# A change to a kernel

A Trainium2 kernel in raw Bass. Each change is traced through the code before it is run; then its result is given, and at the end why.

## The inputs

From the reference program:

~~~python
D_MODEL = 1024
BATCH = 1
SEQ = 256
DEPTH = 1
DEC_BATCH = 1
DEC_SEQ = 512
PAST_LEN = 128
RET_HEADS = 8
RET_DK = 64
RET_DV = 64
RET_WIDTH = RET_HEADS * RET_DV
RET_CHUNK = 128
ROPE_BASE = 10000.0
HG_HEADS = 4
HG_DK = 128
HG_DV = 128
HG_KDIM = HG_HEADS * HG_DK
HG_WIDTH = HG_HEADS * HG_DV
HG_CHUNK = 64
HG_SUB = 8
D_FF = 2816
CONV_W = 3
EPS = 1e-6
IN_SPLITS = (RET_HEADS * RET_DK, RET_HEADS * RET_DK, RET_WIDTH, RET_WIDTH,
             HG_KDIM, HG_KDIM, HG_KDIM, HG_WIDTH, HG_WIDTH, D_MODEL, D_MODEL)
D_IN = 2 * RET_HEADS * RET_DK + 2 * RET_WIDTH + 3 * HG_KDIM + 2 * HG_WIDTH + 2 * D_MODEL
F32 = jnp.float32
kernel_name = "hybrid_retention_hgrn2_convffn_encoder"
_drawn_inputs = setup_inputs
def setup_inputs(seed: int = 0) -> dict:
    key = jax.random.key(seed)
    ks = jax.random.split(key, 16)
    def dense(k, shape, fan_in):
        return jax.random.normal(k, shape, F32) * fan_in ** -0.5
    def gain(k, shape):
        return 1.0 + 0.02 * jax.random.normal(k, shape, F32)
    return {
        "x_prompt": jax.random.normal(ks[0], (BATCH, SEQ, D_MODEL), F32),
        "x_sample": jax.random.normal(ks[1], (DEC_BATCH, DEC_SEQ, D_MODEL), F32),
        "w_in": dense(ks[2], (DEPTH, D_MODEL, D_IN), D_MODEL),
        "lower_bounds": 0.1 * jax.random.normal(ks[3], (DEPTH + 1, 2, HG_KDIM), F32),
        "w_ret_norm": gain(ks[4], (DEPTH, RET_WIDTH)),
        "w_hg_norm": gain(ks[5], (DEPTH, HG_WIDTH)),
        "w_ret_up": dense(ks[6], (DEPTH, RET_WIDTH, D_MODEL), RET_WIDTH),
        "w_hg_up": dense(ks[7], (DEPTH, HG_WIDTH, D_MODEL), HG_WIDTH),
        "w_out": dense(ks[8], (DEPTH, D_MODEL, D_MODEL), D_MODEL),
        "norm_mix": gain(ks[9], (DEPTH, D_MODEL)),
        "norm_ffn": gain(ks[10], (DEPTH, D_MODEL)),
        "w_ffn_in": dense(ks[11], (DEPTH, D_MODEL, 2 * D_FF), D_MODEL),
        "conv_w": dense(ks[12], (DEPTH, CONV_W, D_FF), CONV_W),
        "conv_b": 0.01 * jax.random.normal(ks[13], (DEPTH, D_FF), F32),
        "w_ffn_down": dense(ks[14], (DEPTH, D_FF, D_MODEL), D_FF),
        "norm_final": gain(ks[15], (D_MODEL,)),
    }
def setup_inputs(seed=0):
    import zlib
    import numpy as np
    out = dict(_drawn_inputs(seed))
    spreads = {}
    factors = {'lower_bounds': 8.0,
     'w_ret_norm': 28.754,
     'w_hg_norm': 27.09,
     'norm_mix': 3.305,
     'norm_ffn': 14.338,
     'conv_b': 39.736,
     'norm_final': 8.191}
    for name, (base, spread) in spreads.items():
        noise = np.random.default_rng([zlib.crc32(name.encode()), seed]).standard_normal(out[name].shape)
        drawn = base * np.exp(spread * noise) if base else spread * noise
        out[name] = jnp.asarray(drawn.astype(out[name].dtype))
    for name, factor in factors.items():
        out[name] = (out[name] * factor).astype(out[name].dtype)
    return out
~~~

## The kernel

This version passes the check below. Parts that the changes do not touch are left out, as marked.

~~~python
from contextlib import ExitStack
import numpy as np
import concourse.bass as bass
from concourse import mybir
ALU = mybir.AluOpType
ACT = mybir.ActivationFunctionType
F32 = mybir.dt.float32
F32R = mybir.dt.float32r
U32 = mybir.dt.uint32
P = 128
D = 1024
KD = D // P
NS, NP = 512, 256
T = NS + NP
NT = T // P
GROUPS = ((0, NS), (NS, NP))
# ... lines 17 to 21 left out
EPS = 1e-6
STRIP = NS + 3 * P
FA = 12
UNIT = 1024
U_MIX = 8
U_HG = U_MIX * HEADS_H
U_UP = U_HG + HEADS_H
U_O0 = U_UP + 3 * KD
# ... lines 30 to 37 left out
LEVELS = [1 << i for i in range(9)]
JOBS = ["hoT", "roT", "diag", 1, 2, 4, "hgT", 8, 16, 32, 64, 128, 256, "hgPV", "rvT"]
MERGED = ["roT", "diag", 1, 2, 4, 8, 16, 32, 64]
MOVED = ["hoT", "hgT", 128, 256, "hgPV", "rvT"]
# ... lines 42 to 46 left out
def jobs_done(hd, job):
    return len(JOBS) * hd + JOBS.index(job) - 1
def merged_to(hd, job):
    return len(MERGED) * hd + MERGED.index(job)
def moved_to(hd, job):
    return len(MOVED) * hd + MOVED.index(job)
def after(eng, sem, value):
    if not isinstance(value, int) or value > 0:
        eng.wait_ge(sem, value)
def at(i):
    return bass.ds(i, 1)
def build(nc, x_s, x_p, units, vec, w_final, ident_d, masks_d, rot_d, strips_d, y_s, y_p):
    with ExitStack() as ctx:
        def sem(name):
            return ctx.enter_context(nc.semaphore(name))
        def persistent(name, shape, dtype=F32):
            return ctx.enter_context(nc.sbuf_tensor(name, shape, dtype))
        def region(*tensors):
            with ExitStack() as phase:
                return [phase.enter_context(nc.sbuf_tensor(n, s, d)) for n, s, d in tensors]
        raw = persistent("raw", [P, 2, UNIT])
        split = persistent("split", [P, 4, 2, UNIT], F32R)
        hn = persistent("hn", [P, 2, KD, T], F32R)
# ... lines 70 to 75 left out
        x_in, xn, y32, junk = region(
            ("x_in", [P, NT, D], F32), ("xn0", [P, 2, D], F32), ("y32_0", [P, 2, D], F32), ("junk0", [P, D], F32))
        (oT, _, rot, masks, rgate, osq, otok, tree_t, tree_q, tree_k, qh, yc, pt, vT, hv, swp,
         sig, qT, kT, rv, strips) = region(
            ("oT", [P, KD, T], F32), ("gap0", [P, 2048], F32), ("rot", [P, 2, T], F32),
            ("masks", [P, 7, P], F32), ("rgate", [P, T], F32), ("osq", [P, 2, T], F32), ("otok", [P, 2, T], F32),
            ("tree_t", [P, 4 * T], F32), ("tree_q", [P, 2, T], F32), ("tree_k", [P, 2, T], F32),
            ("qh", [P, T], F32), ("yc", [P, T], F32), ("pt", [P, 4 * NS + 2 * NP], F32),
            ("vT", [P, T], F32), ("hv", [P, T], F32), ("swp", [P, T], F32),
            ("sig", [P, 2, T], F32), ("qT", [P, T], F32), ("kT", [P, T], F32), ("rv", [P, T], F32),
            ("strips", [P, 2, STRIP], F32))
        *_, gated, _, _, tg = region(
            ("a0", [P, KD, T], F32), ("a1", [P, 2048], F32), ("a2", [P, 2, T], F32), ("a3", [P, 7, P], F32),
            ("a4", [P, T], F32), ("a5", [P, 2, T], F32), ("a6", [P, 2, T], F32),
            ("gated", [P, 2, KD, T], F32R), ("a7", [P, 256], F32), ("a8", [P, 2, T], F32), ("tg", [P, 2, T], F32))
        (merged,) = region(("merged", [P, 2, KD, T], F32R))
        _, h, hxn, hy32, hjunk, wfin = region(
            ("b0", [P, 2 * FA * T], F32), ("h", [P, NT, D], F32), ("hxn", [P, 2, D], F32),
            ("hy32", [P, 2, D], F32), ("hjunk", [P, D], F32), ("wfin", [P, D], F32))
        g, _, cb, gl, g32 = region(
            ("g", [P, 2, FA, T], F32R), ("c0", [P, NT * D], F32), ("cb", [P, T], F32),
            ("gl", [P, T], F32), ("g32", [P, T], F32))
        ps = ctx.enter_context(nc.psum_tensor("ps", [P, 8, 512], F32))
        psf = ps[:].rearrange("p b n -> p (b n)")
# ... lines 100 to 103 left out
        hi_split, lo_split, unit_done = sem("hi_split"), sem("lo_split"), sem("unit_done")
        dfree = [sem("dense0_free"), sem("dense1_free")]
        sq_done, var_done, sd_done, xn_done, tr_done, y_done, yhi_done, ylo_done = (
            sem(n) for n in ("sq_done", "var_done", "sd_done", "xn_done", "tr_done", "y_done", "yhi_done", "ylo_done"))
# ... lines 108 to 110 left out
        rs, rp, rpv, ro = sem("ret_scores"), sem("ret_decayed"), sem("ret_pv"), sem("ret_out")
        qk_done, q_up, k_up, yc_done = sem("qk_done"), sem("q_updated"), sem("k_updated"), sem("yc_done")
        mj, mg, mv = sem("mixer_job"), sem("mixer_merged"), sem("mixer_moved")
        sqh, veps, sdh, normed, ghi, glo = (
            sem(n) for n in ("head_sq", "head_var", "head_sd", "head_normed", "gated_hi", "gated_lo"))
        upf, m32, mhi, mlo = sem("up_free"), sem("merged32"), sem("merged_hi"), sem("merged_lo")
        w_done, h_up = sem("wout_done"), sem("h_updated")
        u_free, v_free, c_done, conv_done, gelu_done, g32_done, g_hi, g_lo = (
            sem(n) for n in ("u_free", "v_free", "centre_done", "conv_done", "gelu_done", "g32_done", "g_hi", "g_lo"))
# ... lines 120 to 122 left out
        def _(sp):
            def load(n, parity):
                after(sp, lo_split, n - 1)
# ... lines 126 to 131 left out
            def mixer_loads(hd):
                for u in range(U_MIX):
                    load(hd * U_MIX + u, u % 2)
                    if u == 5:
                        after(sp, rp, 12 * hd)
# ... lines 137 to 144 left out
            sp.wait_ge(unit_done, U_O0)
            sp.dma_start(h[:, 0:4, :], x_s.rearrange("(t p) d -> p t d", p=P)).then_inc(h_ld, 16)
            sp.dma_start(h[:, 4:6, :], x_p.rearrange("(t p) d -> p t d", p=P)).then_inc(h_ld, 16)
            sp.wait_ge(mlo, KD)
# ... lines 149 to 159 left out
        def _(act):
            act.dma_start(vecs[:], vec).then_inc(vec_ld, 16)
            act.dma_start(ident[:], ident_d).then_inc(vec_ld, 16)
            def split_hi(n, slot):
                after(act, raw_ld[slot % 2], 8 * (n - slot % 2) + 16)
                after(act, unit_done, n - 3)
                act.activation(split[:, slot, 0, :], raw[:, slot % 2, :], ACT.Copy).then_inc(hi_split, 1)
            def square(src, t, base, out):
                act.drain()
                act.activation(out, src, ACT.Square, accum_out=stat[:, 0, t:t + 1]).then_inc(sq_done, 1)
            def sqrt(t, base):
                act.wait_ge(var_done, base + t + 1)
                act.activation(stat[:, 2, t:t + 1], stat[:, 1, t:t + 1], ACT.Sqrt).then_inc(sd_done, 1)
            def norm_hi(t, base, y):
                act.wait_ge(y_done, base + t + 1)
                act.activation(hn[:, 0, :, t * P:(t + 1) * P], y[:, t % 2, :].rearrange("p (k n) -> p k n", k=KD),
                               ACT.Copy).then_inc(yhi_done, 1)
            for t in range(2):
                act.wait_ge(x_ld[t], 16)
                square(x_in[:, t, :], t, 0, junk[:])
            for t in range(NT + 1):
                if t < NT:
                    sqrt(t, 0)
                if t + 2 < NT:
                    act.wait_ge(x_ld[t + 2], 16)
# ... lines 185 to 193 stand in the diff
            act.dma_start(rot[:], rot_d).then_inc(mix_ld, 16)
            act.dma_start(masks[:], masks_d).then_inc(mix_ld, 16)
            act.wait_ge(lb_max, 1)
            act.activation(lbt[:, 0:2, :], lb[:], ACT.Exp).then_inc(lb_exp, 1)
            def dense(u):
                return ps[:, 2 * (u % 2):2 * (u % 2) + 2, :].rearrange("p b n -> p (b n)")[:, 0:T]
            def pair(j):
                return ps[:, 4 + 2 * (j % 2):6 + 2 * (j % 2), :].rearrange("p b n -> p (b n)")
            def sigmoid(n, i, u, frees):
                act.wait_ge(unit_done, n + 1)
                after(act, sc, i - 2)
                ins = act.activation(sig[:, u % 2, :], dense(u), ACT.Sigmoid)
                ins.then_inc(sg, 1)
                return ins
            def free_dense(u):
                act.drain().then_inc(dfree[u % 2], 1)
            def copy_y(hd, level):
                i = level.bit_length() - 1
                act.wait_ge(k_up, 9 * hd + 1 + i)
                act.wait_ge(mj, jobs_done(hd, "diag" if i == 0 else LEVELS[i - 1]))
                act.activation(strided(yc[:], 0, [[2 * level, T // (2 * level)], [level, 2], [1, level]]),
                               facing(tree_k[:], level, 0, T), ACT.Copy).then_inc(yc_done, 1)
            def swap(hd, u, i):
                act.wait_ge(unit_done, U_MIX * hd + u + 1)
                after(act, rot_done, 2 * hd + i)
                for q in range(4):
                    to = (q ^ 1) * 32
                    ins = act.activation(swp[to:to + 32, :], dense(u)[q * 32:q * 32 + 32, :], ACT.Copy)
                ins.then_inc(swap_done, 1)
            def turn_v(hd, u, job_before):
                act.wait_ge(unit_done, U_MIX * hd + u + 1)
                after(act, mj, job_before)
                act.activation(vT[:], dense(u), ACT.Copy).then_inc(vt_done, 1)
                free_dense(u)
            def move(hd, job):
                act.wait_ge(mj, jobs_done(hd, job))
                src = pair(JOBS.index(job))
                if job == "hgT":
                    act.activation(hv[:], src[:, 0:T], ACT.Copy).then_inc(mv, 1)
                elif job == "rvT":
                    act.activation(rv[:], src[:, 0:T], ACT.Copy).then_inc(mv, 1)
                elif job == "hgPV":
                    act.activation(otok[:, 0, :], src[:, 0:T], ACT.Copy).then_inc(mv, 1)
                elif job == "hoT":
                    tile = hd + HEADS_H - 1
                    dst, src, w = (oT[:, tile, :], src[:, 0:T], vecs[:, V_GATE + tile:V_GATE + tile + 1]) if isinstance(hd, int) else (
                        oT[:, at(tile), :], src[:, None, 0:T], vecs[:, bass.ds(V_GATE + tile, 1)])
                    act.activation(dst, src, ACT.Copy, scale=w).then_inc(mv, 1)
                elif job == 128:
                    for off, m in ((P, 0), (NS, 1)):
                        act.activation(strided(pt[:], off, [[2 * NS + 2 * P, 2], [1, P]]),
                                       strided(src, m * P, [[2 * P, 2], [1, P]]), ACT.Copy)
                    act.activation(pt[:, 4 * NS + P:4 * NS + 3 * P], src[:, NS:NS + 2 * P], ACT.Copy).then_inc(mv, 1)
                else:
                    act.activation(strided(pt[:], 2 * P, [[NS, 2], [1, 2 * P]]),
                                   strided(src, 0, [[2 * P, 2], [1, 2 * P]]), ACT.Copy)
                    act.activation(strided(pt[:], 2 * NS, [[NS, 2], [1, 2 * P]]),
                                   strided(src, 4 * P, [[2 * P, 2], [1, 2 * P]]), ACT.Copy).then_inc(mv, 1)
            def ret_out(pr):
                act.wait_ge(rpv, 12 * pr + 12)
# ... lines 254 to 259 left out
            def mixer(hd, first):
                n = U_MIX * hd
                if not first:
                    sigmoid(n - 1, 4 * hd, 7, False)
                split_hi(n + 2, 2)
                sigmoid(n, 4 * hd + 1, 0, True)
                free_dense(0)
                split_hi(n + 3, 3)
                sigmoid(n + 1, 4 * hd + 2, 1, True)
                free_dense(1)
                split_hi(n + 4, 0)
                if not first:
                    ret_out(hd - 1)
                    head_sqrt(hd - 1)
                sigmoid(n + 2, 4 * hd + 3, 2, False)
                split_hi(n + 5, 1)
                if not first:
                    move(hd, "hoT")
                copy_y(hd, 1)
                turn_v(hd, 3, 0 if first else jobs_done(hd - 1, "rvT"))
                copy_y(hd, 2)
# ... lines 281 to 298 stand in the diff
                mixer(hd, False)
            sigmoid(U_HG - 1, 16, 7, False)
            split_hi(U_HG + 2, 2)
            sigmoid(U_HG, 17, 0, False)
            split_hi(U_HG + 3, 3)
            sigmoid(U_HG + 1, 18, 1, False)
            split_hi(U_HG + 4, 0)
            ret_out(PAIRS - 1)
            head_sqrt(PAIRS - 1)
            sigmoid(U_HG + 2, 19, 0, False)
            split_hi(U_HG + 5, 1)
            move(HEADS_H, "hoT")
# ... lines 311 to 318 left out
            with act.Fori(0, 2) as i2:
                for jj in range(4):
                    n = U_UP + 12 * i2 + 3 * jj
                    j = 4 * i2 + jj
                    split_hi(n + 2, (3 * jj + 2) % 4)
                    sigmoid(n, 20 + 2 * j + 1, 0, True)
                    free_dense(0)
                    split_hi(n + 3, (3 * jj + 3) % 4)
                    sigmoid(n + 1, 20 + 2 * j + 2, 1, True)
                    free_dense(1)
                    split_hi(n + 4, (3 * jj + 4) % 4)
                    act.wait_ge(m32, j + 1)
                    act.activation(merged[:, 0, at(j), :], tg[:, None, 0, :], ACT.Copy).then_inc(mhi, 1)
            for n in range(U_O0, U_O1):
                split_hi(n + 2, (n + 2) % 4)
            split_hi(U_O1 + 2, 2)
            split_hi(U_O1 + 3, 3)
            for t in range(NT + 1):
                if t < NT:
                    act.wait_ge(h_up, NT + t + 1)
                    square(h[:, t, :], t, NT, hjunk[:])
# ... lines 340 to 346 stand in the diff
                with act.Fori(0, steps) as i:
                    for ff in range(2):
                        n = u0 + 4 * i + 2 * ff
                        f = f0 + 2 * i + ff
                        split_hi(n + 2, (2 * ff + 2) % 4)
                        act.wait_ge(unit_done, n + 1)
                        act.activation(cb[:], psf[:, 6 * 512:6 * 512 + T], ACT.Identity,
                                       bias=vecs[:, bass.ds(V_CONV + 3 * NF + f, 1)],
                                       scale=vecs[:, bass.ds(V_CONV + NF + f, 1)]).then_inc(c_done, 1)
                        split_hi(n + 3, (2 * ff + 3) % 4)
                        act.wait_ge(conv_done, f + 1)
                        act.activation(gl[:], cb[:], ACT.Gelu_apprx_tanh).then_inc(gelu_done, 1)
                        act.wait_ge(g32_done, f + 1)
                        act.activation(g[:, 0, at(2 * i + ff), :], g32[:, None, :], ACT.Copy).then_inc(g_hi, 1)
            ffn(U_FA, 0, FA // 2)
            for n in range(U_DA, U_FB):
                split_hi(n + 2, (n + 2) % 4)
            act.wait_ge(unit_done, U_FB)
            ffn(U_FB, FA, (NF - FA) // 2)
            for n in range(U_DB, UNITS - 2):
                split_hi(n + 2, (n + 2) % 4)
# ... lines 368 to 372 left out
        def _(dve):
            def split_lo(n, slot):
                after(dve, hi_split, n + 1)
                dve.tensor_tensor(split[:, slot, 1, :], raw[:, slot % 2, :], split[:, slot, 0, :].bitcast(F32),
                                  ALU.subtract).then_inc(lo_split, 1)
            def variance(t, base):
                dve.wait_ge(sq_done, base + t + 1)
                dve.tensor_scalar(stat[:, 1, t:t + 1], stat[:, 0, t:t + 1], 1.0 / D, EPS, ALU.mult,
                                  ALU.add).then_inc(var_done, 1)
            def scale(src, t, base, out):
                dve.wait_ge(sd_done, base + t + 1)
                dve.reciprocal(stat[:, 3, t:t + 1], stat[:, 2, t:t + 1])
                dve.drain()
                if t >= 2:
                    dve.wait_ge(tr_done, base + t - 1)
                dve.tensor_scalar(out[:, t % 2, :], src, stat[:, 3, t:t + 1], None, ALU.mult).then_inc(xn_done, 1)
            def weigh(t, base, col, bank, y):
                dve.wait_ge(tr_done, base + t + 1)
                y = y[:, t % 2, :].rearrange("p (k n) -> p k n", k=KD)
# ... lines 392 to 413 stand in the diff
            dve.drain()
            dve.tensor_tensor(lb[:], lrow, lbt[:, 2:3, :].broadcast_to([P, 2, 8]), ALU.subtract).then_inc(lb_max, 1)
            dve.wait_ge(lb_exp, 1)
            dve.tensor_tensor(lbt[:, 2, :], lbt[:, 0, :], lbt[:, 1, :], ALU.add)
            dve.drain()
            dve.reciprocal(lbt[:, 1, :], lbt[:, 2, :])
            dve.drain()
            dve.tensor_tensor(lb[:, 0, :], lbt[:, 0, :], lbt[:, 1, :], ALU.mult)
            dve.drain()
            dve.tensor_scalar(lb[:, 1, :], lb[:, 0, :], -1.0, 1.0, ALU.mult, ALU.add)
            dve.drain()
            def dense(u):
                return ps[:, 2 * (u % 2):2 * (u % 2) + 2, :].rearrange("p b n -> p (b n)")[:, 0:T]
            def pair(j):
                return ps[:, 4 + 2 * (j % 2):6 + 2 * (j % 2), :].rearrange("p b n -> p (b n)")
            def decay(pr, i):
                a, m = divmod(i, 6)
                dve.wait_ge(rs, 12 * pr + i + 1)
                if i >= 4:
                    dve.wait_ge(rpv, 12 * pr + i - 3)
                width = NS if m < 4 else NP
                c0 = STRIP - NS - P * (m % 4)
                dve.tensor_tensor(pt[:, (i % 4) * NS:(i % 4) * NS + width], ps[:, 4 + i % 2, 0:width],
                                  strips[:, a, c0:c0 + width], ALU.mult).then_inc(rp, 1)
# ... lines 438 to 449 left out
            def head_squares(pr):
                dve.wait_ge(sqh, pr + 1)
                for _, square, c0, c1, _ in groups:
                    dve.tensor_reduce(hstat[:, 2, c0:c1], square, mybir.AxisListType.X, ALU.add)
                dve.drain()
                for _, _, c0, c1, width in groups:
                    ins = dve.tensor_scalar(hstat[:, 0, c0:c1], hstat[:, 2, c0:c1], 1.0 / width, EPS, ALU.mult, ALU.add)
                ins.then_inc(veps, 1)
            def head_norm(pr):
# ... lines 459 to 461 left out
                for out, _, c0, c1, width in groups:
                    dve.tensor_tensor(out, out, hstat[:, 2, c0:c1, None].broadcast_to([P, c1 - c0, width]),
# ... lines 464 to 493 left out
            def update(hd, s):
                i = s.bit_length() - 1
                n = T if s < 128 else NS
                c, nb = totals(s), T // s
                if s < 128:
                    dve.wait_ge(yc_done, 7 * hd + i + 1)
                else:
                    dve.wait_ge(mj, jobs_done(hd, s))
                keys = facing(tree_k[:], s, 0, n)
                dve.tensor_tensor(keys, keys, strided(tree_t[:], c + nb + 1, [[2, n // (2 * s)], [-(nb + 1), 2], [0, s]]),
                                  ALU.mult).then_inc(k_up, 1)
                if s < 128:
                    dve.wait_ge(mj, jobs_done(hd, s))
                qs = facing(tree_q[:], s, 0, n)
                dve.tensor_tensor(qs, qs, strided(tree_t[:], c + 1, [[2, n // (2 * s)], [nb - 1, 2], [0, s]]),
                                  ALU.mult).then_inc(q_up, 1)
                if s < 128:
                    two = strided(tree_t[:], c, [[nb, 2], [2, nb // 2], [1, 2]])
                    dve.tensor_tensor(strided(tree_t[:], totals(2 * s), [[nb // 2, 2], [1, nb // 2]]),
                                      two[:, :, :, 0], two[:, :, :, 1], ALU.mult)
                    dve.drain()
            def merge(hd, job):
                j = JOBS.index(job)
                if job == "diag":
                    dve.wait_ge(mj, jobs_done(hd, job))
                for off, step, c0, nc_ in ((0, NS + P, 0, 4), (4 * NS, NP + P, 4, 2)):
                    dst = strided(pt[:], off, [[step, nc_], [1, P]])
                    src = strided(pair(j), c0 * P, [[P, nc_], [1, P]])
                    if job == "diag":
                        ins = dve.tensor_tensor(dst, src, ident[:, None, :].broadcast_to([P, nc_, P]), ALU.mult)
                    else:
                        ins = dve.copy_predicated(dst, masks[:, LEVELS.index(job):LEVELS.index(job) + 1, :].bitcast(U32).broadcast_to([P, nc_, P]), src)
                ins.then_inc(mg, 1)
                dve.drain()
            def rotary(hd, u, i, dst):
                dve.wait_ge(swap_done, 2 * hd + i + 1)
                dve.tensor_tensor(dst[:], dense(u), rot[:, 0, :], ALU.mult)
                dve.tensor_tensor(swp[:], swp[:], rot[:, 1, :], ALU.mult)
                dve.drain().then_inc(dfree[u % 2], 1)
                dve.tensor_tensor(dst[:], dst[:], swp[:], ALU.add).then_inc(rot_done, 1)
            def mixer(hd, first):
                n = U_MIX * hd
                if not first:
                    ret_gate(4 * hd, 7)
                split_lo(n + 2, 2)
                if not first:
                    dve.wait_ge(strip_ld, 16 * hd)
                    dve.wait_ge(mj, jobs_done(hd - 1, "rvT"))
# ... lines 542 to 544 left out
                if not first:
                    for i in range(4, 7):
                        decay(hd - 1, i)
                split_lo(n + 3, 3)
                if not first:
# ... lines 550 to 552 left out
                if not first:
                    for i in range(10, 12):
                        decay(hd - 1, i)
                split_lo(n + 4, 0)
                if not first:
# ... lines 558 to 560 left out
                if not first:
                    ret_finish(hd)
                split_lo(n + 5, 1)
                if first:
                    dve.wait_ge(mix_ld, 32)
                after(dve, rpv, 12 * hd)
                merge(hd, "diag")
                update(hd, 1)
                merge(hd, 1)
                split_lo(n + 6, 2)
                update(hd, 2)
                merge(hd, 2)
                update(hd, 4)
# ... lines 574 to 592 stand in the diff
            ret_gate(16, 7)
            split_lo(U_HG + 2, 2)
            dve.wait_ge(strip_ld, 16 * PAIRS)
            dve.wait_ge(mj, jobs_done(HEADS_H - 1, "rvT"))
            for i in range(4):
                decay(PAIRS - 1, i)
            hg_gate(0, 0)
            for i in range(4, 7):
                decay(PAIRS - 1, i)
            split_lo(U_HG + 3, 3)
            for i in range(7, 10):
                decay(PAIRS - 1, i)
# ... lines 605 to 607 left out
            split_lo(U_HG + 4, 0)
# ... lines 609 to 611 left out
            split_lo(U_HG + 5, 1)
            ret_finish(HEADS_H)
            for i, tile in enumerate(GATED):
# ... lines 615 to 617 left out
                dve.tensor_tensor(gated[:, 1, tile, :], oT[:, tile, :], gated[:, 0, tile, :].bitcast(F32),
                                  ALU.subtract).then_inc(glo, 1)
            dve.drain().then_inc(upf, 1)
            with dve.Fori(0, 2) as i2:
                for jj in range(4):
                    n = U_UP + 12 * i2 + 3 * jj
                    j = 4 * i2 + jj
                    split_lo(n + 2, (3 * jj + 2) % 4)
                    split_lo(n + 3, (3 * jj + 3) % 4)
                    split_lo(n + 4, (3 * jj + 4) % 4)
                    dve.wait_ge(sg, 20 + 2 * j + 2)
                    dve.wait_ge(unit_done, n + 3)
                    dve.tensor_tensor(tg[:, 0, :], psf[:, 4 * 512:4 * 512 + T], sig[:, 0, :], ALU.mult).then_inc(sc, 1)
                    dve.tensor_tensor(tg[:, 1, :], psf[:, 6 * 512:6 * 512 + T], sig[:, 1, :], ALU.mult).then_inc(sc, 1)
                    dve.drain().then_inc(upf, 1)
# ... lines 633 to 637 left out
            def residual(t, half, bank):
                hs = h[:, t, 512 * half:512 * half + 512]
                return dve.tensor_tensor(hs, ps[:, bank, :], hs, ALU.add).then_inc(h_up, 1)
            for n in range(U_O0, U_O1):
                split_lo(n + 2, (n + 2) % 4)
            split_lo(U_O1 + 2, 2)
            dve.wait_ge(h_ld, 32)
            for t in range(NT):
                dve.wait_ge(w_done, t + 1)
                residual(t, 0, t)
            split_lo(U_O1 + 3, 3)
            for t in range(NT + 1):
                if t < NT:
                    dve.wait_ge(w_done, NT + t + 1)
                    residual(t, 1, (6 + t) % 8)
                    if t == 1:
                        dve.drain().then_inc(u_free, 1)
                    if t == 3:
                        dve.drain().then_inc(v_free, 1)
                    variance(t, NT)
# ... lines 658 to 664 stand in the diff
                with dve.Fori(0, steps) as i:
                    for ff in range(2):
                        n = u0 + 4 * i + 2 * ff
                        f = f0 + 2 * i + ff
                        split_lo(n + 2, (2 * ff + 2) % 4)
                        dve.wait_ge(c_done, f + 1)
                        for tap, to, frm in ((0, 1, 0), (2, 0, 1)):
                            for c0, w in GROUPS:
                                cs = cb[:, c0 + to:c0 + to + w - 1]
                                dve.scalar_tensor_tensor(
                                    out=cs, in0=psf[:, 6 * 512 + c0 + frm:6 * 512 + c0 + frm + w - 1],
                                    scalar=vecs[:, bass.ds(V_CONV + tap * NF + f, 1)], in1=cs,
# ... lines 677 to 681 left out
                        split_lo(n + 3, (2 * ff + 3) % 4)
                        dve.wait_ge(gelu_done, f + 1)
                        dve.wait_ge(unit_done, n + 2)
                        dve.tensor_tensor(g32[:], psf[:, 0:T], gl[:], ALU.mult).then_inc(g32_done, 1)
                        dve.drain().then_inc(v_free, 1)
                        dve.wait_ge(g_hi, f + 1)
                        dve.tensor_tensor(g[:, 1, at(2 * i + ff), :], g32[:, None, :],
                                          g[:, 0, at(2 * i + ff), :].bitcast(F32), ALU.subtract).then_inc(g_lo, 1)
            def down(u0, u1, base):
                mid = (u0 + u1) // 2
                for n in range(u0, u1):
                    if n == mid + 1:
                        for t in range(NT):
                            dve.wait_ge(dn, base + t + 1)
                            residual(t, 0, 2 + t)
                    if n + 2 < UNITS:
                        split_lo(n + 2, (n + 2) % 4)
# ... lines 699 to 713 left out
                dve.scalar_tensor_tensor(out=h[:, t, :], in0=h[:, t, :], scalar=stat[:, 3, t:t + 1], in1=wfin[:],
                                         op0=ALU.mult, op1=ALU.mult).then_inc(out_rdy, 1)
        @blk.tensor
        def _(pe):
            def transposes(src, bank, t, base):
                pe.wait_ge(xn_done, base + t + 1)
                for k in range(KD):
                    ins = pe.transpose(ps[:, bank + k // 4, (k % 4) * P:(k % 4 + 1) * P],
                                       src[:, t % 2, k * P:(k + 1) * P], ident[:])
                ins.then_inc(tr_done, 1)
            pe.wait_ge(vec_ld, 32)
            def first_transposes(t):
                if t >= 2:
                    pe.wait_ge(y_done, t - 1)
                transposes(xn, 4 + 2 * (t % 2), t, 0)
            for t in range(4):
                first_transposes(t)
            def passes(out, w_slot, w0, w1, m, mt, cols, start, stop, stationary_w=True):
                for i, (a, b) in enumerate(((0, 0), (0, 1), (1, 0))):
                    w = split[:, w_slot, a, w0:w1]
                    x = m[:, b, mt, cols[0]:cols[1]]
                    ins = pe.matmul(out, w if stationary_w else x, x if stationary_w else w,
                                    start=start and i == 0, stop=stop and i == 2)
                return ins
            def part(n, slot, bank, i):
                if i == 0:
                    pe.wait_ge(lo_split, n + 1)
                (c0, w), ks = (GROUPS[0], range(2 * i, 2 * i + 2)) if i < 4 else (GROUPS[1], range(4 * (i - 4), 4 * (i - 4) + 4))
                for k in ks:
                    ins = passes(ps[:, bank + (i >= 4), 0:w], slot, k * P, (k + 1) * P, hn, k, (c0, c0 + w), k == 0, k == KD - 1)
                if i == 5:
                    ins.then_inc(unit_done, 1)
            def banks(j):
                return 4 + 2 * (j % 2)
            def score(pr, i):
                a, m = divmod(i, 6)
                c0, w = GROUPS[m // 4]
                if i >= 2:
                    pe.wait_ge(rp, 12 * pr + i - 1)
                pe.matmul(ps[:, 4 + i % 2, 0:w], kT[64 * a:64 * a + 64, m * P:(m + 1) * P],
                          qT[64 * a:64 * a + 64, c0:c0 + w], start=True, stop=True).then_inc(rs, 1)
            def values(pr, i):
                a, m = divmod(i, 6)
                c0, w = GROUPS[m // 4]
                pe.wait_ge(rp, 12 * pr + i + 1)
                for c in range(w // P):
                    col = c * P + 64 * a
                    ins = pe.matmul(ps[:, 6 + m // 4, col:col + 64], pt[:, (i % 4) * NS + c * P:(i % 4) * NS + (c + 1) * P],
                                    rv[:, m * P + 64 * a:m * P + 64 * a + 64], start=a == 0 and m in (0, 4) and c == 0,
                                    stop=m in (3, 5), skip_group_check=True)
                ins.then_inc(rpv, 1)
            def retention_start(pr):
                pe.wait_ge(rot_done, 2 * pr + 2)
                pe.wait_ge(mv, moved_to(pr, "rvT"))
# ... lines 768 to 773 left out
            def job(hd, what, first=False):
# ... lines 775 to 780 left out
                elif first and j < 4:
# ... lines 782 to 786 left out
                out = lambda c0, w: psf[:, b * 512 + c0:b * 512 + c0 + w]
                tok = lambda c: (c * P, (c + 1) * P)
                if what == "diag":
                    pe.wait_ge(qk_done, hd + 1)
                    for c in range(NT):
                        ins = pe.matmul(out(c * P, P), yc[:, c * P:(c + 1) * P], qh[:, c * P:(c + 1) * P], start=True, stop=True)
                elif what in ("hoT", "roT"):
                    x = ("hoT", "roT").index(what)
                    pe.wait_ge(normed, 2 * hd - 1 + x)
                    for c in range(NT):
                        ins = pe.transpose(out(c * P, P), otok[:, x, c * P:(c + 1) * P], ident[:])
                elif what in ("hgT", "rvT"):
                    pe.wait_ge(vt_done, 2 * hd + (1 if what == "hgT" else 2))
                    for c in range(NT):
                        ins = pe.transpose(out(c * P, P), vT[:, c * P:(c + 1) * P], ident[:])
                elif what == "hgPV":
                    pe.wait_ge(mg, merged_to(hd, 64))
                    pe.wait_ge(mv, moved_to(hd, 256))
                    for c in range(NT):
                        keys = range(4) if c < 4 else range(4, 6)
                        for m in keys:
                            s0 = m * NS + c * P if m < 4 else 4 * NS + (m - 4) * NP + (c - 4) * P
                            ins = pe.matmul(out(c * P, P), pt[:, s0:s0 + P], hv[:, m * P:(m + 1) * P],
                                            start=m == keys[0], stop=m == keys[-1])
                elif what < 128:
# ... lines 812 to 814 left out
                    for c in range(NT):
                        ins = pe.matmul(out(c * P, P), yc[:, c * P:(c + 1) * P], facing(tree_q[:], what, c * P, P),
                                        start=True, stop=True)
                else:
# ... lines 819 to 822 left out
                    for m in range(NT if what == 128 else 4):
                        right = (m // cb_) % 2
                        q0 = (m // (2 * cb_)) * 2 * what + (0 if right else what)
                        ins = pe.matmul(out(m * what, what), tree_k[:, right, m * P:(m + 1) * P],
                                        tree_q[:, 1 - right, q0:q0 + what], start=True, stop=True)
                ins.then_inc(mj, 1)
            WHEN = {(3, 5): "diag", (4, 1): 1, (4, 3): 2, (4, 5): 4, (5, 0): "hgT", (5, 2): 8,
                    (5, 4): 16, (6, 0): 32, (6, 2): 64, (6, 5): 128, (7, 1): 256, (7, 3): "hgPV", (7, 5): "rvT"}
            def mixer_part(hd, first, u, i):
                k = 6 * u + i
                if not first and k == 1:
                    retention_start(hd - 1)
                if not first and 2 <= k < 14:
                    retention_part(hd - 1, k - 2)
                if not first and (u, i) == (3, 2):
                    job(hd, "hoT")
                    job(hd, "roT")
# ... lines 840 to 854 stand in the diff
                mixer(hd, False)
            for u in range(HEADS_H):
                pe.wait_ge(dfree[u % 2], 16 + u // 2)
                for i in range(6):
# ... lines 859 to 865 stand in the diff
                    j = 4 * i2 + jj
                    for u in range(2):
                        pe.wait_ge(dfree[u], 18 + j)
# ... lines 869 to 874 stand in the diff
                            for k in range(4 * kind, 4 * kind + 4):
                                ins = passes(ps[:, 4 + 2 * kind + b, 0:w], (3 * jj + 2) % 4, k * P, (k + 1) * P,
                                             gated, k, (c0, c0 + w), k % 4 == 0, k % 4 == 3)
                    ins.then_inc(unit_done, 1)
            def rows(n, k2, m, mt, t, bank, start, stop):
                return passes(ps[:, bank, :], n % 4, 512 * k2, 512 * k2 + 512, m, mt, (t * P, (t + 1) * P),
# ... lines 881 to 893 stand in the diff
                if k % 2 == 1:
                    pe.drain().then_inc(unit_done, 1)
            def second_transposes(t):
                if t > 0:
                    pe.wait_ge(y_done, NT + t)
                transposes(hxn, 4, t, NT)
            for t in range(NT):
                if t < NT:
                    if t >= 2:
                        pe.wait_ge(h_up, t - 1)
                    for k in range(KD):
                        n = U_O1 + k // 2
                        if t == 0 and k % 2 == 0:
                            pe.wait_ge(lo_split, n + 1)
                        ins = rows(n, k % 2, merged, k, t, (6 + t) % 8, k == 0, k == KD - 1)
                        if t == NT - 1 and k % 2 == 1 and k < KD - 1:
                            ins.then_inc(unit_done, 1)
                    ins.then_inc(w_done, 1)
                    if t == NT - 1:
                        pe.drain().then_inc(unit_done, 1)
                if t == 1:
                    pe.wait_ge(h_up, NT)
                if 0 < t < NT:
                    second_transposes(t - 1)
            def ffn_step(u0, f0, i2, last_tile):
                for ff in range(2):
# ... lines 920 to 931 stand in the diff
                        part(n + 1, 2 * ff + 1, 0, i)
            def ffn(u0, f0, i0, steps):
                with pe.Fori(i0, steps) as i2:
                    ffn_step(u0, f0, i2, False)
            def down(u0, u1, tiles, f_done, base, by_token):
                mid = (u0 + u1) // 2
                for half in range(2):
                    for n in range(u0 if half == 0 else mid, mid if half == 0 else u1 - by_token):
                        pe.wait_ge(lo_split, n + 1)
                        first = n in (u0, mid)
                        last = n + 1 in (mid, u1)
                        if first and half == 0:
                            pe.wait_ge(u_free, f_done + 1)
                        if first and half == 1:
                            pe.wait_ge(v_free, f_done + 1)
                        for k2 in range(2):
# ... lines 948 to 950 left out
                            for t in range(NT):
                                if first and k2 == 0 and half == 1 and t >= 2:
                                    pe.wait_ge(h_up, base + t - 1)
                                ins = rows(n, k2, g, k, t, (2 + t, t)[half], first and k2 == 0, last and k2 == 1)
                                if last and k2 == 1:
                                    ins.then_inc(dn, 1)
                        pe.drain().then_inc(unit_done, 1)
                for t in range(NT if by_token else 0):
                    for n in range(u1 - by_token, u1):
                        if t == 0:
                            pe.wait_ge(lo_split, n + 1)
                        for k2 in range(2):
                            ins = rows(n, k2, g, 2 * (n - mid) + k2, t, t, False, n == u1 - 1 and k2 == 1)
                    ins.then_inc(dn, 1)
# ... lines 965 to 970 left out
def _tables():
# ... lines 972 to 974 left out
    pos = np.concatenate([np.arange(NS), np.arange(NP)]).astype(f32)
# ... lines 976 to 988 left out
def _units(w_in, w_ret_up, w_hg_up, w_out, w_ffn_in, w_ffn_down):
    def cols(w, c0):
        return w[:, c0:c0 + P].reshape(KD, P, P).transpose(1, 0, 2).reshape(P, UNIT)
    def rows(w, k, half):
        return w[2 * k * P:2 * (k + 1) * P, 512 * half:512 * half + 512].reshape(2, P, 512).transpose(1, 0, 2).reshape(P, UNIT)
    rq, rk, rv, rg, hq, ff, fb, hi, hg, ga, gb = 0, 512, 1024, 1536, 2048, 2560, 3072, 3584, 4096, 4608, 5632
    out = []
    for i in range(HEADS_H):
        out += [cols(w_in, c + i * P) for c in (ff, fb, hq, hi, rq, rk, rv, rg)]
    out += [cols(w_in, hg + i * P) for i in range(HEADS_H)]
    up = np.concatenate([w_ret_up, w_hg_up], 0)
    for j in range(KD):
        out += [cols(w_in, ga + j * P), cols(w_in, gb + j * P), cols(up, j * P)]
    out += [rows(w_out, k, half) for half in range(2) for k in range(KD // 2)]
# ... lines 1003 to 1008 left out
def kernel(**inputs):
# ... lines 1010 to 1027 left out
    outs = [nc.dram_tensor(k, [n, D], F32, kind="ExternalOutput").ap() for k, n in (("y_s", NS), ("y_p", NP))]
    build(nc, *args, *outs)
    r = run_bass_kernel_spmd(nc, [arrays], core_ids=[0]).results[0]
    return r["y_p"].reshape(1, NP, D), r["y_s"].reshape(1, NS, D)
~~~

## The check

Each version is built for the chip and then run in the instruction-level simulator with its race detector on. The run must end, and the outputs must be finite and agree with the reference within bounds. A version can fail by a data race, a semaphore race, a deadlock, NaN or inf, wrong values, a read of memory that it has not written, or a refusal by the build. The simulator fills memory that was never written with NaN and refuses most reads of bytes that still belong to an earlier tile.

## Change 1, to the kernel above

~~~diff
--- before.py
+++ after.py
@@ -185,9 +185,9 @@
                     square(x_in[:, t + 2, :], t + 2, 0, junk[:])
                 if t > 0:
                     norm_hi(t - 1, 0, y32)
+                if t == 1:
+                    split_hi(0, 0)
                 if t == 2:
-                    split_hi(0, 0)
-                if t == 3:
                     split_hi(1, 1)
             act.wait_ge(yhi_done, NT)
             act.wait_ge(ylo_done, NT)
@@ -281,18 +281,19 @@
                 split_hi(n + 6, 2)
                 copy_y(hd, 4)
                 swap(hd, 4, 0)
+                copy_y(hd, 8)
                 move(hd, "hgT")
-                copy_y(hd, 8)
                 split_hi(n + 7, 3)
                 copy_y(hd, 16)
+                copy_y(hd, 32)
                 swap(hd, 5, 1)
-                copy_y(hd, 32)
+                copy_y(hd, 64)
                 split_hi(n + 8, 0)
-                copy_y(hd, 64)
                 turn_v(hd, 6, jobs_done(hd, "hgT"))
+                after(act, rpv, 12 * hd)
+                move(hd, 128)
                 split_hi(n + 9, 1)
-                after(act, rpv, 12 * hd)
-                for job in (128, 256, "hgPV", "rvT"):
+                for job in (256, "hgPV", "rvT"):
                     move(hd, job)
             mixer(0, True)
             with act.Fori(1, HEADS_H) as hd:
@@ -340,7 +341,7 @@
                     sqrt(t, NT)
                 if t > 0:
                     norm_hi(t - 1, NT, hy32)
-                if t == NT - 1:
+                if t == NT - 2:
                     split_hi(U_FA, 0)
                     split_hi(U_FA + 1, 1)
             def ffn(u0, f0, steps):
@@ -392,22 +393,26 @@
                 dve.tensor_tensor(y,
                                   ps[:, bank:bank + 2, :].rearrange("p b (k n) -> p (b k) n", n=P),
                                   vecs[:, col:col + KD, None].broadcast_to([P, KD, P]), ALU.mult).then_inc(y_done, 1)
+            def norm_low(t, base, y):
                 dve.wait_ge(yhi_done, base + t + 1)
+                y = y[:, t % 2, :].rearrange("p (k n) -> p k n", k=KD)
                 dve.tensor_tensor(hn[:, 1, :, t * P:(t + 1) * P], y,
                                   hn[:, 0, :, t * P:(t + 1) * P].bitcast(F32), ALU.subtract).then_inc(ylo_done, 1)
                 dve.drain()
             dve.wait_ge(vec_ld, 32)
             variance(0, 0)
-            for t in range(NT + 1):
+            for t in range(NT + 2):
                 if t < NT:
                     scale(x_in[:, t, :], t, 0, xn)
                 if t + 1 < NT:
                     variance(t + 1, 0)
-                if t > 0:
+                if 0 < t <= NT:
                     weigh(t - 1, 0, V_MIX, 4 + 2 * ((t - 1) % 2), y32)
+                if t > 1:
+                    norm_low(t - 2, 0, y32)
+                if t == 2:
+                    split_lo(0, 0)
                 if t == 3:
-                    split_lo(0, 0)
-                if t == 4:
                     split_lo(1, 1)
             lrow = vecs[:, V_LB:V_LB + 16].rearrange("p (r c) -> p r c", r=2)
             dve.tensor_tensor(lbt[:, 2, :], lrow[:, 0, :], lrow[:, 1, :], ALU.max)
@@ -574,19 +579,19 @@
                 merge(hd, 4)
                 after(dve, rs, 12 * hd)
                 rotary(hd, 4, 0, qT)
-                split_lo(n + 7, 3)
                 update(hd, 8)
                 merge(hd, 8)
+                split_lo(n + 7, 3)
                 update(hd, 16)
                 merge(hd, 16)
-                rotary(hd, 5, 1, kT)
-                split_lo(n + 8, 0)
                 update(hd, 32)
                 merge(hd, 32)
+                rotary(hd, 5, 1, kT)
                 update(hd, 64)
+                split_lo(n + 8, 0)
                 merge(hd, 64)
+                update(hd, 128)
                 split_lo(n + 9, 1)
-                update(hd, 128)
             mixer(0, True)
             with dve.Fori(1, HEADS_H) as hd:
                 mixer(hd, False)
@@ -658,7 +663,8 @@
                     scale(h[:, t, :], t, NT, hxn)
                 if t > 0:
                     weigh(t - 1, NT, V_FFN, 4, hy32)
-                if t == NT - 1:
+                    norm_low(t - 1, NT, hy32)
+                if t == NT - 2:
                     split_lo(U_FA, 0)
                     split_lo(U_FA + 1, 1)
             def ffn(u0, f0, steps):
@@ -840,15 +846,29 @@
                 if u > 3 or (u, i) == (3, 5):
                     if (u, i) in WHEN:
                         job(hd, WHEN[u, i], first)
+            def first_units():
+                for c in range(NT // 2):
+                    for u in range(2):
+                        if c == 0:
+                            pe.wait_ge(lo_split, u + 1)
+                        if u == 0:
+                            pe.wait_ge(ylo_done, 2 * c + 2)
+                        c0 = 2 * c * P
+                        bank = 2 * u + c // 2
+                        for k in range(KD):
+                            ins = passes(ps[:, bank, c0 % NS:c0 % NS + 2 * P], u, k * P, (k + 1) * P, hn, k,
+                                         (c0, c0 + 2 * P), k == 0, k == KD - 1)
+                        if c == NT // 2 - 1:
+                            ins.then_inc(unit_done, 1)
+                        if c == 0:
+                            first_transposes(4 + u)
             def mixer(hd, first):
-                for u in range(U_MIX):
+                if first:
+                    first_units()
+                for u in range(2 if first else 0, U_MIX):
                     after(pe, dfree[u % 2], 4 * hd + u // 2)
                     for i in range(6):
-                        if first and (u, i) in ((0, 0), (0, 4)):
-                            pe.wait_ge(ylo_done, (4, NT)[i // 4])
                         part(U_MIX * hd + u, u % 4, 2 * (u % 2), i)
-                        if first and u == 0 and i < 2:
-                            first_transposes(4 + i)
                         mixer_part(hd, first, u, i)
             mixer(0, True)
             with pe.Fori(1, HEADS_H) as hd:
@@ -859,7 +879,6 @@
                     part(U_HG + u, u, 2 * (u % 2), i)
                     if (u, i) != (3, 5):
                         mixer_part(HEADS_H, False, u, i)
-            pe.wait_ge(glo, KD)
             with pe.Fori(0, 2) as i2:
                 for jj in range(4):
                     n = U_UP + 12 * i2 + 3 * jj
@@ -869,6 +888,7 @@
                         for i in range(6):
                             part(n + u, (3 * jj + u) % 4, 2 * u, i)
                     pe.wait_ge(lo_split, n + 3)
+                    pe.wait_ge(glo, KD)
                     pe.wait_ge(upf, j + 1)
                     for kind in range(2):
                         for b, (c0, w) in enumerate(GROUPS):
@@ -881,13 +901,14 @@
                               start, stop, stationary_w=False)
             pe.wait_ge(dfree[0], 26)
             pe.wait_ge(dfree[1], 26)
-            pe.wait_ge(upf, KD + 1)
             for k in range(KD):
                 n = U_O0 + k // 2
                 if k % 2 == 0:
                     pe.wait_ge(lo_split, n + 1)
                 pe.wait_ge(mlo, k + 1)
                 for t in range(NT):
+                    if k == 0 and t == 4:
+                        pe.wait_ge(upf, KD + 1)
                     ins = rows(n, k % 2, merged, k, t, t, k == 0, k == KD - 1)
                     if k == KD - 1:
                         ins.then_inc(w_done, 1)
@@ -920,12 +941,21 @@
                     n = u0 + 4 * i2 + 2 * ff
                     f = f0 + 2 * i2 + ff
                     pe.wait_ge(u_free, f + 1)
+                    if last_tile and ff == 0:
+                        pe.wait_ge(ylo_done, NT + 4)
+                        for i in range(4):
+                            part(n, 2 * ff, 6, i)
+                        second_transposes(NT - 1)
+                        pe.wait_ge(v_free, f + 1)
+                        for i in range(4):
+                            part(n + 1, 2 * ff + 1, 0, i)
+                        pe.wait_ge(ylo_done, 2 * NT)
+                        for i in (4, 5):
+                            part(n, 2 * ff, 6, i)
+                        for i in (4, 5):
+                            part(n + 1, 2 * ff + 1, 0, i)
+                        continue
                     for i in range(6):
-                        if last_tile and ff == 0 and i == 0:
-                            pe.wait_ge(ylo_done, NT + 4)
-                        if last_tile and ff == 0 and i == 4:
-                            second_transposes(NT - 1)
-                            pe.wait_ge(ylo_done, 2 * NT)
                         part(n, 2 * ff, 6, i)
                     pe.wait_ge(v_free, f + 1)
                     for i in range(6):
~~~

### Trace

1. The hunks, in order.
- ACT norm loop: `split_hi(0,0)`, `split_hi(1,1)` move from t=2,3 to t=1,2 (raw, split, `hi_split`).
- ACT mixer: `copy_y(hd, 8)` goes before `move "hgT"`, 32 before `swap(5,1)`, 64 before `split_hi(n+8)`, `move(hd,128)` before `split_hi(n+9)` (`yc`, `pt`, `swp`, `mv`, `yc_done`).
- ACT ffn norm: U_FA splits move from t=5 to t=4.
- DVE: `weigh` is cut into `weigh` and `norm_low`; the first loop runs to NT+2 with `norm_low` one trip later; splits at t=2,3.
- DVE mixer: `split_lo(n+7)`, `rotary(5)`, `split_lo(n+8)`, `update(128)` are reordered.
- DVE ffn norm: `norm_low` follows `weigh`; splits at t=4.
- PE: `first_units` replaces units 0 and 1 of the first mixer (banks 0 to 3).
- PE: `glo` wait moves into the up loop; `upf, KD+1` moves to t=4 of k=0; the last tile of `ffn_step` is reordered (banks 6, 7, 0, 1).

2. ACT first loop. Order: sqrt(0), square(2), then t=1: sqrt(1), square(3), norm_hi(0), split_hi(0); t=2: sqrt(2), square(4), norm_hi(1), split_hi(1). `split_hi(0)` waits `raw_ld[0] >= 16`. The load of unit n waits `lo_split, n-1`, so units 0 and 1 load with no wait. `unit_done, n-3` is vacuous. DVE: `split_lo(0)` stands at t=2 after scale(2), variance(3), weigh(1), norm_low(0), and waits `hi_split >= 1`. norm_low(0) waits `yhi_done >= 1`, and norm_hi(0) precedes split_hi(0). All forward.

3. Cycles in the norm. DVE t=2: scale(2) waits `sd_done 3` and `tr_done 1`. ACT sqrt(2) at t=2 waits `var_done 3`, which variance(2) gives at DVE t=1, needing `sq_done 3` from square(2) at ACT t=0. ACT norm_hi(1) at t=2 waits `y_done 2`, from weigh(1) at DVE t=2, needing `tr_done 2`. PE transposes(1) needs xn_done 2 from DVE t=1. No circle. At t=3, weigh(2) needs tr_done 3; PE tile 2 waits `y_done 1`. Tile 3 waits `y_done 2`. Clear.

4. Does delaying norm_low let `y32` be overwritten? y32 has two slots. weigh(t-1) writes slot (t-1)%2 at trip t; norm_low(t-2) reads slot t%2 afterwards. The previous reader of the slot weigh(t-1) writes is norm_low(t-3), issued at trip t-1 and followed by `dve.drain()`. The ACT reader norm_hi(t-3) was awaited by that norm_low through `yhi_done >= t-2`. So weigh(2) at trip 3 overwrites slot 0 after norm_low(0) at trip 2. Closed. The write of y by weigh and the read by norm_low on DVE: norm_low(t-1) awaits `yhi_done >= t`, which ACT gives after waiting `y_done`, so completion is carried through.

5. Ends of that loop. At t=6: scale and variance are skipped, weigh(5), norm_low(4); t=7: `0 < t <= NT` is false and norm_low(5) runs. `ylo_done` reaches 6. ACT waits `ylo_done >= NT` before loading rot and masks, after norm_hi(5); good. `split_lo(1)` at t=3 needs `hi_split 2`, from ACT t=2 after norm_hi(1). Good.

6. `first_units`. PE has queued tiles 0 to 3. c=0, u=0: `lo_split >= 1`, `ylo_done >= 2`; columns 0 to 256 in bank 0. Then `first_transposes(4)` waits `y_done >= 3` and `xn_done 5`, in banks 4, 5; u=1: `lo_split >= 2`, bank 2, then `first_transposes(5)`. Does `ylo_done 2` depend on a later PE step? norm_low(1) runs at DVE t=3, after scale(3) (tr_done 2), weigh(2) (tr_done 3): PE tiles 2 is queued earlier. `lo_split 1` at DVE t=2. `lo_split 2` at t=3, after norm_low(1). At t=4 scale(4) waits tr_done 3, weigh(3) tr_done 4; both precede. At t=5 scale(5) waits tr_done 4 and weigh(4) tr_done 5, which PE gives after c=0,u=0, whose waits were met by t=3. At t=6 weigh(5) wants tr_done 6, given after c=0,u=1. c=1 wants `ylo_done 4` (t=5), c=2 wants 6 (t=7). No cycle.

7. Banks: bank = 2u + c//2, so c=0,1 give bank 0 (u=0) at columns 0 and 256, and c=2 gives bank 1 at c0%512=0. For u=1 banks 2, 2, 3. The dense view covers 512+256 columns, as `part` does. c=1 begins with start in bank 0 after the c=0 group has finished its eight k: `first_mm` clears the bank's bits, not its data, and the closed group is never added to again. Each group is open alone. Within one group the accumulation over k and three passes is sequential. Are the readers of banks 0 to 3 early? ACT reads dense only after `unit_done 1`, incremented at c=2,u=0, when MATMULs complete in order. For u=1 `unit_done 2`. Counts match the old 1 and 2.

8. The dropped neighbours: `after(pe, dfree[u%2], 0)` was vacuous at hd=0. `mixer_part(0, True, u, i)` for u=0,1: the first condition needs `not first`; the job needs u>3 or (3, 5). For first nothing was done. The transposes(4), (5) are kept. `part` for u=2 waits `lo_split 3`: split_hi(2,2) on ACT waits raw_ld (load waits `lo_split 1`), then sigmoid(0) waits unit_done 1. Fine. Free dense for u=2: dfree[0] >= 1 comes from sigmoid(0).

9. hn reads: c=0 reads hn columns 0 to 256, tiles 0, 1, both hi and lo written at `ylo_done 2`; `ylo_done` follows `yhi_done` per tile. Closed. The banks 4 to 7 used by tiles 4, 5: tile 4 waits y_done 3 (weigh(2) read banks 4, 5 done), tile 5 waits y_done 4.

10. ACT mixer order versus DVE. ACT: copy_y(4), swap(4,0), copy_y(8), move hgT, split_hi(n+7), copy_y(16), copy_y(32), swap(5,1), copy_y(64), split_hi(n+8), turn_v. DVE: update4, merge4, rotary(4), update8, merge8, split_lo(n+7), update16, merge16, update32, merge32, rotary(5), update64, split_lo(n+8), merge64, update128, split_lo(n+9). copy_y(8) waits `k_up 9hd+4` and mj for job 4. k_up counts are updates 1, 2, 4 and so on: index i=3 needs 4 increments, so the initial k_up (before update 1) is part of the count; copy_y(8) needs update(4) done, i.e. k_up after update4 = 1+3. update(8) follows copy_y(8). Job 8 on PE at (5,2).

11. Which PE jobs need what? Order: job 4 at (4,5), hgT (5,0), 8 at (5,2), 16 (5,4), 32 (6,0), 64 (6,2), 128 (6,5). Unit 5's part 0 waits `lo_split n+6`; unit 6 `n+7`; unit 7 `n+8`, with n=8hd. `part(n+6)` at u=6,i=0 precedes job 32, and needs split_lo(n+6), which is `split_lo(n+6, 2)` earlier in the mixer, unchanged. Unit 7 at (7,0) comes after job 128, needs split_lo(n+7) on DVE, now after merge8: earlier than job 16's merges. It needs split_hi(n+7) on ACT, after copy_y(8), move hgT. copy_y(8) needs mj of job 4; move hgT needs mj of hgT. No circle with DVE update8, which waits only `yc_done` 7hd+4.

12. DVE split_lo(n+7) waits `hi_split n+8`. split_hi(n+7) on ACT waits `unit_done n+4` and its raw load, which waits `lo_split n+6`. Unit n+3 is done early. Before it, merge8 waits for job 8's matmul, at (5,2), needing unit 5 part: `lo_split n+6` = split_lo(n+5). Also `dfree[1]` for u=5 (from turn_v(3)) is met. Job 8 needs yc_done and q; hgT needs vt_done. For unit 6, dfree[0] must come from rotary(4), ahead of update8. Good.

13. rotary(5) now follows merge32. PE unit 7 waits `dfree[1]` count 4hd+3, given by rotary(5) (u%2=1). rotary(5) waits swap_done, ACT swap(5,1), after copy_y(32), which needs mj job 16 at (5,4) and update16. Swap(5,1) needs unit_done n+6, produced at (5,5). merge32 needs job 32 at (6,0), which lies before unit 7. So PE unit 6 must run: needs dfree[0] (rotary 4), `lo_split n+7`. All earlier. No cycle. Retention unaffected: rot_done is needed next trip.

14. swp reuse: swap(5,1) waits rot_done 2hd+1, from rotary(4). Fine. update64 waits copy_y(64): ACT needs mj job 32, k_up from update32. ACT copy_y(64) stands after swap(5,1), which DVE rotary(5) awaits. Then split_lo(n+8) wants split_hi(n+8) on ACT after copy_y(64), whose waits are unit_done n+5, and raw load needing lo_split n+7 (split_lo(n+6)). Fulfilled. yc overwrites: copy_y(64) waits job 32 finished. Good.

15. update(128) now precedes split_lo(n+9). It waits mj for 128 minus one per jobs_done (the count excludes this job's index offset), as `jobs_done = 15hd + index - 1`; with roT and hoT absent in head 0, first trip, "diag"(index 2) gives 1, i.e. diag done. So jobs_done(hd,128) means job 128 complete, at (6,5). Job 128 needs update64's results and merge... its waits lie in left-out lines. Unit 6 parts need only lo_split n+7 of the splits, and dfree[0] from rotary(4). Split_lo(n+9) feeds unit n+9, which comes after this trip, and the load of n+11. Load of n+9 waits lo_split n+8 = split_lo(n+7). Job 256 at (7,1) needs update(128): unit 7 part 0 needs lo_split n+8 = split_lo(n+7), done. Good.

16. ACT `move(hd,128)` before `split_hi(n+9)`. It waits job 128. turn_v(6) waits unit_done n+7 at (6,5). In PE (6,5), job 128 follows the part. DVE update64 and merge64 do not wait on split_hi(n+9). The `rpv` wait keeps its place before the move. pt overlap with merge64: move 128 writes pt columns P to 2P-block pieces that diag masks do not write; disjoint as before. The pair banks: job 128 uses pair(11%2=1), 256 pair 0; PE waits for mv/mg in left-out lines.

17. Split slot risk: split_hi(n+9) is delayed only; `unit_done` guard unchanged.

18. ffn norm splits at t=4. split_hi(U_FA) waits `unit_done U_FA-3`, and slot reuse: U_FA = U_O1+4 presumably, so unit_done U_O1+1 is required, and slot 1 needs U_O1+2. PE gives U_O1 units' unit_done only at t==NT-1=5, during k=1,3,5 and by a drain after k=7. At ACT t=4: norm_hi(3), then split_hi(U_FA) waits PE tile 5 matmuls. PE order: tile 4 matmuls, second_transposes(3), tile 5 matmuls, then second_transposes(4). second_transposes(3) needs xn_done(3) and y_done NT+3. Tile 5 matmuls wait `h_up >= 4`. So they are reached after second_transposes(3).

19. Is there a circle? ACT t=4: square(4) waits h_up NT+5, from DVE t=4's residual(4) needing w_done of tile 4. sqrt(4) needs variance(4), norm_hi(3) needs weigh(3) at DVE t=4 needing tr_done of tile 3: second_transposes(3), after PE tile 4. It waits `y_done NT+3`, weigh(2) at DVE t=3. Also `xn_done NT+4`, scale(3) at t=3. DVE t=4 then norm_low(3) needs norm_hi(3), then split_lo waits hi_split, from ACT after PE tile 5 k=1. PE tile 5 waits nothing from DVE t=4 except h_up 4 (old). It needs lo_split for U_O1 units at t==0 only. So it proceeds. Raw loads for U_FA wait lo_split U_FA-1 = split_lo(U_O1+2), split_lo(U_FA-2), and U_FA+1 needs split_lo(U_O1+3), done before the loop. No deadlock. PE bank for tile 5 is (6+5)%8=3, read by no one pending: first-half bank 3 residual waited by h_up 4. Good.

20. u_free/v_free: `h_up` etc. unaffected; scale(t) for base NT waits tr_done NT+t-1, unchanged.

21. `glo` wait: gated is read first in the `kind` matmuls, after the wait in the loop. The parts before it write banks 0 to 3 and read hn and split. unit_done for n, n+1 now fires earlier; ACT sigmoid writes `sig` after `sc` count 19 or so (i-2 with i=20+2j+1). For j=0 i=21: sc>=19. sig slot 0's last user is hg gate 18 or 19, reading sig; slots alternate, so use i-2 is the same slot: closed. But region overlap: `tg` vs swp/sig? tg follows the sizes: gated offset equals tree_t, 12288 words; oT through otok prefix is identical. gated spans 12288 of tree_t 3072, tree_q 1536, tree_k 1536, qh 768, yc 768, pt 2560, vT 768, hv 768 = 11776, plus swp 512 of 768; a7 256 completes swp; a8 is sig; tg is qT, kT. So sig is not under gated. Its DVE writer of tg waits unit_done n+3, past glo. Dense PSUM: dfree[u] 18+j guards banks 0 to 3. Banks 4 to 7 wait upf. DVE splits are after the gated code on DVE's queue, so lo_split arrives late anyway; units U_UP and U_UP+1 (lo_split U_UP+1) come from splits in the hg phase. Closed.

22. `upf, KD+1` moved. k=0: t=0..3 write banks 0 to 3, guarded by dfree 26 each; `upf` guards banks 4 to 7 read by DVE's `tg`. t=4 is bank 4, wait before it. t=5 bank 5. mlo k+1=1 is waited. Banks 6, 7 are used next by tiles 0 and 1 of the second half; upf is passed by then. Row tiles conflict: none. Closed.

23. Last-tile step. First `u_free f+1`, `ylo_done NT+4`; parts 0 to 3 of unit n into bank 6 (512 columns), then second_transposes(5) into banks 4, 5, waits y_done NT+5. Then `v_free 1`; DVE gives v_free at t=3 early. Parts 0 to 3 of n+1 in bank 0, hn tiles 0 to 3. part i==0 waits lo_split n+2 = split_lo(U_FA+1), at DVE t=4, before weigh(4): no need of tile 5 transposes. Tile 4 transposes precede on PE. Is bank 0 free? h tile 2 (bank (6+2)%8=0) residual: v_free comes after residual at t=3, bank 1. Bank 6, 7: u_free at t=1. Good.

24. Then `ylo_done 2NT`: needs weigh(5), norm_low(5) at DVE t=6, needing tr_done 12. Provided. Parts 4, 5 of n go to bank 7, of n+1 to bank 1; unit_done increments at i==5 in order n, n+1. ACT's centre waits unit_done n+1 and DVE n+2. `part` with i=4 starts k=0..3 and i=5 k=4..7 in bank+1, group closed per bank. The interleaving keeps groups in different banks. `continue` skips only what the general code does; whatever closes `ffn_step` printed ends at `part(n+1,...)`.

25. The `last_tile` caller is in left-out lines; the wait values assume f=0, n=U_FA, as before. second_transposes(5) with y_done NT+5: weigh(4) at DVE t=5, needing tile 4 transposes: done at PE t=5. Good.

26. Weighing. No fault was met. The riskiest new access is the y32 slot rewrite after the delayed `norm_low`, closed by that function's `dve.wait_ge(yhi_done, base + t + 1)` and `dve.drain()`; next the two groups sharing bank 0 in `first_units`, closed by each finishing its k loop before the next starts. Remaining doubt sits in the left-out job waits of the mixer. The forecast is a pass.

Verdict before the run: it passes the check (chance of passing: 81 in 100).

### Result

The version passed the check.

## Why change 1 passed

A near version deadlocked:

~~~text
DeadlockException: Deadlock detected!
simulate(): machine quiescent with 14 timeline(s) still parked — deadlock:
  Core 0: DVE waits for PE, PE waits for DVE.
  The program has branches, so an instruction said to be still to come may never run.
  Core 0: DVE is stuck at I-1221 (TensorTensor, kernel.py:393): tr_done (Sem123) is 2 and must be >= 3. PE I-2463 (Matmult, kernel.py:727) would add 1, but comes 33 instructions after I-2429, where PE is stuck; 9 more instructions would add to it.
  Core 0: PE is stuck at I
~~~

From that version to this one:

~~~diff
--- before.py
+++ after.py
@@ -186,7 +186,7 @@
                 if t > 0:
                     norm_hi(t - 1, 0, y32)
+                if t == 1:
+                    split_hi(0, 0)
                 if t == 2:
-                    split_hi(0, 0)
-                if t == 3:
                     split_hi(1, 1)
             act.wait_ge(yhi_done, NT)
@@ -411,7 +411,7 @@
                 if t > 1:
                     norm_low(t - 2, 0, y32)
+                if t == 2:
+                    split_lo(0, 0)
                 if t == 3:
-                    split_lo(0, 0)
-                if t == 4:
                     split_lo(1, 1)
             lrow = vecs[:, V_LB:V_LB + 16].rearrange("p (r c) -> p r c", r=2)
@@ -733,5 +733,5 @@
                     pe.wait_ge(y_done, t - 1)
                 transposes(xn, 4 + 2 * (t % 2), t, 0)
-            for t in range(2):
+            for t in range(4):
                 first_transposes(t)
             def passes(out, w_slot, w0, w1, m, mt, cols, start, stop, stationary_w=True):
@@ -861,6 +861,6 @@
                         if c == NT // 2 - 1:
                             ins.then_inc(unit_done, 1)
-                        if c < NT // 2 - 1:
-                            first_transposes(2 * c + 2 + u)
+                        if c == 0:
+                            first_transposes(4 + u)
             def mixer(hd, first):
                 if first:
~~~

The weakest place is the start-up, where `norm_low` now runs one trip later. PE's first matmuls in `first_units` wait `lo_split` 1 and `ylo_done` 2. The second `ylo_done` increment is norm_low(1), at DVE trip 3, behind weigh(2) on the same queue. weigh(2) waits `tr_done` 3, given by the transposes of tile 2. This version queues them first: `for t in range(4):` / `first_transposes(t)` stands ahead of the matmuls. Tiles 4 and 5 follow under `if c == 0:`, and weigh(4) and weigh(5) are reached only later.

The near version had `range(2)` and `first_transposes(2 * c + 2 + u)`, so tile 2 was transposed after the first matmul group. Its message fits: DVE, likely in weigh(2), is stuck with `tr_done` at 2 and needing 3, while the PE transpose comes 33 instructions after PE's stuck point. PE's wait is cut off. It is likely `lo_split` 1, since there `split_lo(0, 0)` stood at trip 3, behind weigh(2); `ylo_done` 2 would close the same circle. Moving the splits alone, with `range(2)`, would still leave `ylo_done` 2 behind weigh(2) (not run).

The rule comes from the code: each engine's queue meets its waits in program order, and the message confirms the circle.

On a chip. No chip run of this version is shown, and a pass in the simulator leaves that open.

The trace in hindsight. Step 6 decided it: tile 2's transposes are queued before `first_units`. Step 6's "whose waits were met by t=3" holds for the c=0,u=0 matmuls alone: the transposes giving `tr_done` 5 also wait `xn_done` 5, from scale(4) at trip 4, still before weigh(4). Three side remarks are false. Step 11, update8 "waits only `yc_done` 7hd+4": for s below 128 `update` also waits `mj` for its own job, here job 8, before it scales the queries. Step 12, "merge8 waits for job 8's matmul": `merge` waits only for "diag"; update(8) holds that wait. Step 21, "DVE splits are after the gated code": `split_lo(U_HG + 4, 0)` and `split_lo(U_HG + 5, 1)` stand before it, and PE's second unit needs `lo_split` U_UP+2, not U_UP+1. Steps 11, 15 and 16 rested on left-out job waits, step 18 on U_FA being U_O1+4, step 25 on an unseen caller. The pass settles those doubts in the simulator only.

To carry over. When a low-part step is delayed by a trip and matmuls are moved up to wait on it, list what the delayed step's queue must pass first, and check that the consuming engine has already queued every producer of those waits that lies on its own queue.
